# A change to a kernel

A Trainium2 kernel in raw Bass. Each change is traced through the code before it is run; then its result is given, and at the end why.

## The inputs

From the reference program:

~~~python
D_MODEL = 1024
BATCH = 1
SEQ = 256
DEPTH = 1
GRID_W = 64
CTX_LEN = 256
N_MIXERS = 2
MIXER_NA = 0
MIXER_CONV = 1
N_HEADS = 16
HEAD_DIM = D_MODEL // N_HEADS
WIN_ROWS = 8
WIN_COLS = 16
CONV_WIDTH = 31
N_EXPERTS = 32
TOP_K = 4
D_EXPERT = D_MODEL
SWIGLU_LIMIT = 7.0
SWIGLU_ALPHA = 1.702
EXPERT_BLOCK = 256
NORM_EPS = 1e-6
kernel_name = "hybrid_natten_conformer_moe_diffusion_block"
_drawn_inputs = setup_inputs
def setup_inputs(seed: int = 0) -> dict:
    key = jax.random.key(seed)
    ks = jax.random.split(key, 24)
    d, e, f = D_MODEL, N_EXPERTS, D_EXPERT
    n_na = len(range(MIXER_NA, DEPTH, N_MIXERS))
    n_conv = len(range(MIXER_CONV, DEPTH, N_MIXERS))
    nrm = lambda k, shp, s: jax.random.normal(k, shp, jnp.float32) * s
    return {
        'x': nrm(ks[0], (BATCH, SEQ, d), 1.0),
        'c': nrm(ks[1], (BATCH, d), 1.0),
        'ctx': nrm(ks[2], (BATCH, CTX_LEN, d), 1.0),
        'c_ctx': nrm(ks[3], (d,), 1.0),
        'w_ada': nrm(ks[4], (DEPTH, d, 6 * d), 0.5 * d ** -0.5),
        'b_ada': nrm(ks[5], (DEPTH, 6 * d), 0.01),
        'norm_g': 1.0 + nrm(ks[6], (DEPTH, 4, d), 0.1),
        'w_qkv': nrm(ks[7], (n_na, d, 3 * d), d ** -0.5),
        'w_o': nrm(ks[8], (n_na, d, d), d ** -0.5),
        'rpb': nrm(ks[9], (n_na, N_HEADS, 2 * WIN_ROWS - 1, 2 * WIN_COLS - 1), 0.1),
        'w_pw1': nrm(ks[10], (n_conv, d, 2 * d), d ** -0.5),
        'b_pw1': nrm(ks[11], (n_conv, 2 * d), 0.01),
        'w_dw': nrm(ks[12], (n_conv, CONV_WIDTH, d), CONV_WIDTH ** -0.5),
        'b_dw': nrm(ks[13], (n_conv, d), 0.01),
        'cn_g': 1.0 + nrm(ks[14], (n_conv, d), 0.1),
        'cn_b': nrm(ks[15], (n_conv, d), 0.01),
        'w_pw2': nrm(ks[16], (n_conv, d, d), d ** -0.5),
        'b_pw2': nrm(ks[17], (n_conv, d), 0.01),
        'w_router': nrm(ks[18], (DEPTH, d, e), d ** -0.5),
        'b_router': nrm(ks[19], (DEPTH, e), 0.01),
        'w_gu': nrm(ks[20], (DEPTH, e, d, 2 * f), d ** -0.5),
        'b_gu': nrm(ks[21], (DEPTH, e, 2 * f), 0.01),
        'w_down': nrm(ks[22], (DEPTH, e, f, d), f ** -0.5),
        'b_down': nrm(ks[23], (DEPTH, e, d), 0.01),
    }
def setup_inputs(seed=0):
    import zlib
    import numpy as np
    out = dict(_drawn_inputs(seed))
    spreads = {}
    factors = {'rpb': 3.64, 'b_router': 2.826, 'b_gu': 8.0, 'b_down': 8.0}
    for name, (base, spread) in spreads.items():
        noise = np.random.default_rng([zlib.crc32(name.encode()), seed]).standard_normal(out[name].shape)
        drawn = base * np.exp(spread * noise) if base else spread * noise
        out[name] = __import__('jax').numpy.asarray(drawn.astype(out[name].dtype))
    for name, factor in factors.items():
        out[name] = (out[name] * factor).astype(out[name].dtype)
    return out
~~~

## The kernel

This version passes the check below. Parts that the changes do not touch are left out, as marked.

~~~python
from contextlib import ExitStack
import concourse.bass as bass
from concourse import mybir
F32 = mybir.dt.float32
BF16 = mybir.dt.bfloat16
I32 = mybir.dt.int32
U32 = mybir.dt.uint32
ALU = mybir.AluOpType
ACT = mybir.ActivationFunctionType
AX = mybir.AxisListType
P = 128
D = 1024
KC = D // P
SEQ = 256
CTX = 256
TT = SEQ // P
TA = (SEQ + CTX) // P
KEYS = SEQ + CTX
HEADS = 16
HD = D // HEADS
GRID_W = 64
WIN_ROWS, WIN_COLS = 8, 16
RPB_R, RPB_C = 2 * WIN_ROWS - 1, 2 * WIN_COLS - 1
ROWS = SEQ // GRID_W
BROWS = ROWS + 2
E = 32
TOPK = 4
EPS = 1e-6
LIMIT = 7.0
ALPHA = 1.702
MASKED = -1e30
SLOTS = 64
BANK = 512
GU = 2 * D
UNIT = GU
UNITS = 12
UC = D // P
RING = 4
def build(nc, x, c_cols, ctx, w_ada, b_ada_cols, b_ada, norm_cols, norm_g, w_qkv, w_o, rpb,
          w_router, b_router, w_gu, b_gu, w_down, b_down, out):
    with ExitStack() as stack:
        def sb(name, shape, dt=F32):
            return stack.enter_context(nc.sbuf_tensor(name, shape, dt))
        def sem(name):
            return stack.enter_context(nc.semaphore(name))
        psum = stack.enter_context(nc.psum_tensor("psum", [P, 8, BANK], F32))
# ... lines 47 to 63 left out
        acc = parena[:, 12 * D:14 * D].rearrange("p (t n) -> p t n", t=TT)
        h2T = parena[:, 2 * D:4 * D].rearrange("p (k n) -> p k n", k=KC)
        bd_sb = parena[0:E, 12 * D:13 * D]
        eq, geq = (parena[:, 13 * D + i * 256:13 * D + (i + 1) * 256]
                   .rearrange("p (t k e) -> p t k e", t=TT, k=TOPK) for i in range(2))
        x_sb = sb("x_sb", [P, TT, D])
        h2 = sb("h2", [P, TT, D])
# ... lines 71 to 73 left out
        work = sb("work", [P, 6 * D])
# ... lines 75 to 79 left out
        square = work[:, 5 * D:6 * D]
        scaled = work[:, 3 * D:5 * D].rearrange("p (t n) -> p t n", t=TT)
        probsT = [a.rearrange("p (k n) -> p k n", k=TA) for a in (work[:, 5 * D:6 * D], parena[:, 0:D])]
        xg_sb, gate_sb, up_sb, sig_sb, hid_sb, y_sb = (work[:, i * BANK:(i + 1) * BANK] for i in range(6))
        xgT, hidT = (work[:, i * BANK:(i + 1) * BANK].rearrange("p (c h s) -> p c h s", c=KC // 2, h=2)
                     for i in (6, 7))
        sel = work[:, 8 * BANK:8 * BANK + TT * SLOTS].rearrange("p (t s) -> p t s", t=TT)
        sel_gate = work[:, 9 * BANK:9 * BANK + TT * 2 * SLOTS].rearrange("p (t c s) -> p t c s", t=TT, c=2)
        selT = work[:, 10 * BANK:10 * BANK + SEQ]
        bgu_raw = ring2[0:3 * E, :]
        bgu3 = sb("bgu3", [3 * E, GU], BF16)
        expert_no = sb("expert_no", [3 * E, 1])
        pick = sb("pick", [3 * E, SLOTS], BF16)
        wr_sb = sb("wr_sb", [P, KC, E])
        br_sb = sb("br_sb", [P, E])
        ident = sb("ident", [P, P])
        flip = sb("flip", [P, P])
        before = sb("before", [P, P])
        ones = sb("ones", [P, P])
        slot_no = sb("slot_no", [P, SEQ])
# ... lines 100 to 106 left out
        ss = sb("ss", [P, 12])
# ... lines 108 to 125 left out
        pos = sb("pos", [P, TT, E])
        nblk = sb("nblk", [1, E])
        one_row = sb("one_row", [1, E])
        cum = sb("cum", [1, E + 1])
        first_block = sb("first_block", [1, E + 1], I32)
# ... lines 131 to 138 left out
        squares, vars_ready, std_ready, rstd_ready, xn_ready = (
            sem(n) for n in ("squares", "vars_ready", "std_ready", "rstd_ready", "xn_ready"))
# ... lines 141 to 159 left out
        units_used, sel_ready, selT_ps, selT_sb = (
            sem(n) for n in ("units_used", "sel_ready", "selT_ps", "selT_sb"))
        xg_ps, xg_sb_ready, gu_ps, swiglu, sig_ready = (
            sem(n) for n in ("xg_ps", "xg_sb_ready", "gu_ps", "swiglu", "sig_ready"))
        xgT_ps, xgT_sb, hidT_ps, hidT_sb = (sem(n) for n in ("xgT_ps", "xgT_sb", "hidT_ps", "hidT_sb"))
        y_ps, y_ready, comb_ps, comb_taken = (
            sem(n) for n in ("y_ps", "y_ready", "comb_ps", "comb_taken"))
        fin_step, fin_ready = sem("fin_step"), sem("fin_ready")
        block = stack.enter_context(nc.Block())
        N_CONST = 12
        COUNTED = UNITS - 2
        XG, TURN, GATE, UP, YB, COMB, SELB = 0, 1, 2, 3, 4, 5, 7
        def unit_at(third, u):
            third, n = (third + u // 6) % 3, u % 6
            arena = parena if third == 2 else warena
            base = 0 if third == 2 else third * 6 * UNIT
            return arena[:, base + n * UNIT:base + (n + 1) * UNIT]
        def load_unit(sp, e, third, u):
            ex = bass.ds(e, 1)
            if u < KC:
                src = w_gu[ex, u * P:(u + 1) * P, :].rearrange("o p n -> (o p) n")
                dst = unit_at(third, u)
            else:
                f = 2 * (u - KC)
                src = w_down[ex, f * P:(f + 2) * P, :].rearrange("o (c p) n -> (o p) c n", c=2)
                dst = unit_at(third, u).rearrange("p (c n) -> p c n", c=2)
            sp.dma_start(dst, src).then_inc(unit_in[u], 16)
        def wait_unit_used(sp, u, blocks):
            if u == KC - 1:
                sp.wait_ge(gu_ps, 2 * blocks)
            elif u == UNITS - 1:
                sp.wait_ge(y_ps, blocks)
            else:
                sp.wait_ge(units_used, COUNTED * blocks + (u + 1 if u < KC else u))
        @block.sync
        def _(sp):
# ... lines 196 to 203 left out
            for b in range(6):
                if b >= 2:
                    sp.wait_ge(ada_used, 2 * (b - 1))
                sp.dma_start(qkv_blk[b], wq[:, :, b * BANK:(b + 1) * BANK]).then_inc(qkv_in[b], 16)
            sp.wait_ge(proj_ps, 8)
            for i in range(4):
# ... lines 210 to 216 left out
            sp.dma_start(wr_sb[:], w_router[0].rearrange("(k p) e -> p k e", p=P)).then_inc(tables_in, 16)
            sp.dma_start(br_sb[:], b_router.to_broadcast([P, E])).then_inc(tables_in, 16)
            sp.wait_ge(proj_ps, 16)
            sp.dma_start(wo_sb, w_o[0].rearrange("(k p) n -> p k n", p=P)).then_inc(wo_in, 16)
# ... lines 221 to 224 left out
            for part in range(3):
                sp.dma_start(bgu_raw[part * E:(part + 1) * E, :], b_gu).then_inc(bgu_in, 16)
            sp.wait_ge(scores_ps, HEADS)
            for u in range(KC, UNITS):
# ... lines 229 to 236 left out
                sp.wait_ge(unit_in[u], 16)
                load_unit(sp, 1, 2, u)
            def load_expert(e, third, units):
                before_last = sp.value_load(first_block[0:1, bass.ds(e - 1, 1)], min_val=0, max_val=4 * E)
                last = sp.value_load(first_block[0:1, bass.ds(e, 1)], min_val=1, max_val=4 * E)
                for u in units:
                    if u < 6:
                        wait_unit_used(sp, u + 6, before_last)
                    else:
                        wait_unit_used(sp, u - 6, last)
                    sp.wait_ge(unit_in[u], landed)
                    load_unit(sp, e, third, u)
                sp.reg_add(landed, landed, 16)
# ... lines 250 to 256 left out
            for t in range(TT):
                sp.wait_ge(fin_ready, t + 1)
                sp.dma_start(out[0, t * P:(t + 1) * P, :], h2[:, t, :]).then_inc(out_done, 16)
            sp.wait_ge(out_done, 16 * TT)
        @block.gpsimd
        def _(pool):
            made = 0
            def make(ins):
                nonlocal made
                made += 1
                ins.then_inc(const_ready, 1)
                pool.wait_ge(const_ready, made)
# ... lines 269 to 285 left out
            for i in range(4 * KC):
# ... lines 287 to 290 left out
                if i >= RING:
                    last = i - RING
                    pool.wait_ge(ada_step, (KC + 1) * (last // KC) + last % KC + 1)
                pool.dma_start(ring[i % RING], w_ada[0, k * P:(k + 1) * P, (2 + cb) * D:(3 + cb) * D]) \
                    .then_inc(ring_in[i % RING], 16)
# ... lines 296 to 315 left out
            def part_of(ins):
                nonlocal split
                split += 1
                ins.then_inc(bgu_step, 1)
                pool.wait_ge(bgu_step, split)
# ... lines 321 to 328 left out
        def _(pe):
            pe.wait_ge(const_ready, N_CONST)
            pe.wait_ge(silu_ready, 2)
            def turn_tokens(k):
                if k == 0:
                    pe.wait_ge(xn_ready, TA)
                if k >= 4:
                    pe.wait_ge(xT_dve if k % 2 == 0 else xT_act, k // 2 - 1)
                for t in range(TA):
                    mm = pe.transpose(psum[:, k % 4, t * P:(t + 1) * P], xn[:, t, k * P:(k + 1) * P], ident[:])
                mm.then_inc(xT_ps, 1)
# ... lines 340 to 353 left out
            def ada_sum(cb):
                pe.wait_ge(ada_step, (KC + 1) * (cb + 1))
                if cb >= 1:
                    pe.wait_ge(rows_ready, cb)
                for h in range(2):
                    mm = pe.matmul(psum[:, 6 + h, :], ones[:], ada_acc[:, h * BANK:(h + 1) * BANK],
                                   start=True, stop=True)
                mm.then_inc(ada_sum_ps, 1)
# ... lines 362 to 402 left out
            def turn_probs(h):
                pe.wait_ge(norm_ready, h + 1)
                if h >= 1:
                    pe.wait_ge(probsT_sb, h)
                for k in range(TA):
                    for t in range(TT):
                        o = (k % 2) * SEQ + t * P
                        mm = pe.transpose(psum[:, 4 + k // 2, o:o + P], probs[h % 2][:, t, k * P:(k + 1) * P], ident[:])
                mm.then_inc(probsT_ps, 1)
            def values(j):
                pe.wait_ge(probsT_sb, 2 * j + 2)
                if j < 2:
                    pe.wait_ge(rows_ready, 4)
                else:
                    pe.wait_ge(oT_ready, j - 1)
                for k in range(TA):
                    for o in range(2):
                        h = 2 * j + o
                        mm = pe.matmul(psum[o * HD:(o + 1) * HD, 6 + j % 2, 0:SEQ], v_sb[:, k, h * HD:(h + 1) * HD],
                                       probsT[o][:, k, :], start=(k == 0), stop=(k == TA - 1))
                mm.then_inc(pv_ps, 1)
# ... lines 424 to 439 left out
            for k in range(KC):
                if k >= 4:
                    pe.wait_ge(h2T_dve if k % 2 == 0 else h2T_act, k // 2 - 1)
                for t in range(TT):
                    mm = pe.transpose(psum[:, k % 4, t * P:(t + 1) * P], h2[:, t, k * P:(k + 1) * P], ident[:])
# ... lines 445 to 457 left out
            pe.matmul(psum[:, 5, 2 * E:3 * E], ones[:], member[:, 0, :], start=True, stop=False)
            pe.matmul(psum[:, 5, 2 * E:3 * E], ones[:], member[:, 1, :], start=False, stop=True).then_inc(pos_ps, 1)
            pe.wait_ge(gates_ready, TT)
            for t in range(TT):
# ... lines 462 to 467 left out
                    mm = pe.matmul(psum[:, 2 * t + h, :], gatesT[:, t * P:(t + 1) * P],
                                   bd_sb[:, h * BANK:(h + 1) * BANK], start=True, stop=True)
            mm.then_inc(bdown_ps, 1)
            def combine(g, n):
                t, h = n // 2, n % 2
                if n == 0:
                    pe.wait_ge(y_ready, g + 1)
                    pe.wait_ge(selT_sb, g + 1)
                pe.wait_ge(comb_taken, 4 * g + n + 3)
                half = slice(h * SLOTS, (h + 1) * SLOTS)
                pe.matmul(psum[:, COMB + h, :], selT[half, t * P:(t + 1) * P], y_sb[half, :],
                          start=True, stop=True).then_inc(comb_ps, 1)
            pe.wait_ge(blocks_ready, 1)
            pe.wait_ge(bgu_step, 6)
            pe.wait_ge(comb_taken, 4)
            def expert(e, third):
                unit = [unit_at(third, u) for u in range(UNITS)]
                g_first = pe.value_load(first_block[0:1, bass.ds(e, 1)], min_val=0, max_val=4 * E)
                g_end = pe.value_load(first_block[0:1, bass.ds(e + 1, 1)], min_val=1, max_val=4 * E)
                with pe.Fori(g_first, g_end) as g:
                    pe.wait_ge(sel_ready, g + 1)
                    pe.wait_ge(selT_sb, g + 1)
                    for t in range(TT):
                        mm = pe.transpose(psum[:, SELB, t * P:(t + 1) * P],
                                          sel_gate[:, t].rearrange("p c s -> p (c s)"), ident[:])
                    mm.then_inc(selT_ps, 1)
                    for t in range(TT):
                        for h in range(2):
                            mm = pe.matmul(psum[h * SLOTS:(h + 1) * SLOTS, XG, :], sel[:, t, :],
                                           h2[:, t, h * BANK:(h + 1) * BANK], start=(t == 0), stop=(t == TT - 1))
                    mm.then_inc(xg_ps, 1)
                    combine(g, 0)
                    pe.wait_ge(xg_sb_ready, g + 1)
                    for c in range(KC // 2):
                        mm = pe.transpose(psum[:, TURN, c * P:(c + 1) * P], xg_sb[:, c * P:(c + 1) * P], ident[:])
                    mm.then_inc(xgT_ps, 1)
                    combine(g, 1)
                    for b in range(2):
                        for h in range(2):
                            c0 = b * D + h * BANK
                            pe.matmul(psum[h * SLOTS:(h + 1) * SLOTS, GATE + b, :], pick[:], bgu3[:, c0:c0 + BANK],
                                      start=True, stop=False)
                    pe.wait_ge(xgT_sb, g + 1)
                    for k in range(KC):
                        pe.wait_ge(unit_in[k], 16 * e + 16)
                        for b in range(2):
                            for h in range(2):
                                c0 = b * D + h * BANK
                                mm = pe.matmul(psum[h * SLOTS:(h + 1) * SLOTS, GATE + b, :], xgT[:, k % 4, k // 4, :],
                                               unit[k][:, c0:c0 + BANK], start=False, stop=(k == KC - 1))
                            if k == KC - 1:
                                mm.then_inc(gu_ps, 1)
                        if k < KC - 1:
                            mm.then_inc(units_used, 1)
                    combine(g, 2)
                    combine(g, 3)
                    pe.wait_ge(swiglu, 4 * g + 4)
                    for c in range(KC // 2):
                        mm = pe.transpose(psum[:, TURN, c * P:(c + 1) * P], hid_sb[:, c * P:(c + 1) * P], ident[:])
                    mm.then_inc(hidT_ps, 1)
                    pe.wait_ge(hidT_sb, g + 1)
                    for f in range(KC):
                        if f % 2 == 0:
                            pe.wait_ge(unit_in[KC + f // 2], 16 * e + 16)
                        for h in range(2):
                            mm = pe.matmul(psum[h * SLOTS:(h + 1) * SLOTS, YB, :], hidT[:, f % 4, f // 4, :],
                                           unit[KC + f // 2][:, (f % 2) * D + h * BANK:(f % 2) * D + (h + 1) * BANK],
                                           start=(f == 0), stop=(f == KC - 1))
                        if f == KC - 1:
                            mm.then_inc(y_ps, 1)
                        elif f % 2 == 1:
                            mm.then_inc(units_used, 1)
            with pe.Fori(0, E // 3) as i:
                for r in range(3):
                    expert(pe.snap(3 * i + r), 2 * r % 3)
            for e in range(E - E % 3, E):
                expert(e, 2 * e % 3)
            total = pe.value_load(first_block[0:1, E:E + 1], min_val=1, max_val=4 * E)
            for n in range(4):
                combine(total, n)
        @block.scalar
        def _(act):
            act.wait_ge(consts_in, 48)
            act.activation(csig[:], c_sb[:], ACT.Sigmoid).then_inc(csig_ready, 1)
            for t in range(TA):
# ... lines 553 to 557 left out
                if t > 0:
                    act.wait_ge(squares, t)
                act.activation(square, src, ACT.Square, accum_out=ss[:, t:t + 1]).then_inc(squares, 1)
            def deviation(n, lo, hi):
                act.wait_ge(vars_ready, n)
                act.activation(std[:, lo:hi], var[:, lo:hi], ACT.Sqrt).then_inc(std_ready, 1)
            deviation(1, 0, TA)
            for k in range(1, KC, 2):
                act.wait_ge(xT_ps, k + 1)
                act.copy(hT[:, k, :], psum[:, k % 4, :]).then_inc(xT_act, 1)
            act.wait_ge(xT_act, KC // 2)
            act.wait_ge(a1_ready, 2)
# ... lines 570 to 574 left out
            for n in range(24):
# ... lines 576 to 583 left out
                ins.then_inc(proj_sb, 1)
            def take_heads(j):
                act.wait_ge(pv_ps, j + 1)
                act.copy(oT[:, j, :], psum[:, 6 + j % 2, 0:SEQ]).then_inc(oT_ready, 1)
            for h in range(HEADS):
                act.wait_ge(negmax_ready, h + 1)
# ... lines 590 to 593 left out
                for t in range(TT):
                    act.activation(probs[h % 2][:, t, :], psum[:, 2 * (h % 2) + t, :], ACT.Exp,
                                   bias=negmax[:, h, t:t + 1],
                                   accum_out=psumexp[:, h, t:t + 1]).then_inc(probs_ready, 1)
                if h >= 3 and h % 2 == 1:
                    take_heads((h - 3) // 2)
            take_heads(KC - 1)
            for t in range(TT):
                act.wait_ge(attn_out_ps, t + 1)
                act.wait_ge(squares, TA + t)
                act.activation(square, psum[:, 4 + 2 * t:6 + 2 * t, :].rearrange("p b n -> p (b n)"), ACT.Square,
                               accum_out=ss[:, 4 + t:5 + t]).then_inc(squares, 1)
            deviation(2, 4, 6)
            for t in range(TT):
                act.wait_ge(x1_ready, t + 1)
                act.wait_ge(squares, TA + 2 + t)
                act.activation(square, x_sb[:, t, :], ACT.Square, accum_out=ss[:, 6 + t:7 + t]).then_inc(squares, 1)
            deviation(3, 6, 8)
            for k in range(1, KC, 2):
                act.wait_ge(h2T_ps, k + 1)
                act.copy(h2T[:, k, :], psum[:, k % 4, 0:SEQ]).then_inc(h2T_act, 1)
            act.wait_ge(route, 1)
            for t in range(TT):
                act.activation(e4[:, t, :], top8[:, t, 0:TOPK], ACT.Exp, bias=ntop[:, t:t + 1],
                               accum_out=e4s[:, t:t + 1]).then_inc(top_exp, 1)
            act.wait_ge(blocks_ready, 1)
            act.wait_ge(bdown_ps, 1)
            for t in range(TT):
                for h in range(2):
                    act.copy(acc[:, t, h * BANK:(h + 1) * BANK], psum[:, 2 * t + h, :]).then_inc(comb_taken, 1)
            turned = psum[:, TURN, :].rearrange("p (c h s) -> p c h s", c=KC // 2, h=2)
            with act.Fori(0, E) as e:
                g_first = act.value_load(first_block[0:1, bass.ds(e, 1)], min_val=0, max_val=4 * E)
                g_end = act.value_load(first_block[0:1, bass.ds(e + 1, 1)], min_val=1, max_val=4 * E)
                with act.Fori(g_first, g_end) as g:
                    act.wait_ge(xg_ps, g + 1)
                    act.copy(xg_sb, psum[:, XG, :]).then_inc(xg_sb_ready, 1)
                    act.wait_ge(xgT_ps, g + 1)
                    act.copy(xgT, turned).then_inc(xgT_sb, 1)
                    act.wait_ge(swiglu, 4 * g + 1)
                    act.activation(sig_sb, gate_sb, ACT.Sigmoid, scale=ALPHA).then_inc(sig_ready, 1)
                    act.wait_ge(hidT_ps, g + 1)
                    act.copy(hidT, turned).then_inc(hidT_sb, 1)
                    act.wait_ge(y_ps, g + 1)
                    act.copy(y_sb, psum[:, YB, :]).then_inc(y_ready, 1)
            for t in range(TT):
                act.wait_ge(fin_step, t + 1)
                act.wait_ge(squares, TA + 4 + t)
                act.activation(square, acc[:, t, :], ACT.Square, accum_out=ss[:, 8 + t:9 + t]).then_inc(squares, 1)
            deviation(4, 8, 10)
        @block.vector
        def _(dve):
            def inverse_deviation(n, n_squares, lo, hi):
                dve.wait_ge(squares, n_squares)
                dve.tensor_scalar(var[:, lo:hi], ss[:, lo:hi], 1.0 / D, EPS, ALU.mult, ALU.add).then_inc(vars_ready, 1)
                dve.wait_ge(std_ready, n)
                dve.reciprocal(rstd[:, lo:hi], std[:, lo:hi]).then_inc(rstd_ready, 1)
                dve.wait_ge(rstd_ready, n)
# ... lines 652 to 656 left out
            for t in range(TA):
                src = x_sb[:, t, :] if t < TT else ctx_sb[:, t - TT, :]
                dve.tensor_scalar(xn[:, t, :], src, rstd[:, t:t + 1], None, ALU.mult).then_inc(xn_ready, 1)
            def take_tokens(k):
                dve.wait_ge(xT_ps, k + 1)
                dve.tensor_copy(hT[:, k, :], psum[:, k % 4, :]).then_inc(xT_dve, 1)
# ... lines 663 to 669 left out
            dve.tensor_tensor(ada[:].rearrange("p (b c) v -> p b c v", b=4), adaT,
                              bac[:].rearrange("p (b c) -> p b c", b=4).unsqueeze(3).to_broadcast([P, 4, 4, 2]),
                              ALU.add).then_inc(a1_ready, 1)
            dve.wait_ge(a1_ready, 1)
            dve.scalar_tensor_tensor(out=a1[:], in0=ada[:, KC:2 * KC, :], scalar=1.0,
                                     in1=ng0[:].unsqueeze(2).to_broadcast([P, KC, 2]),
                                     op0=ALU.add, op1=ALU.mult).then_inc(a1_ready, 1)
            dve.wait_ge(a1_ready, 2)
            dve.wait_ge(xT_dve, KC // 2)
            for v in range(2):
                for k in range(0, KC, 2):
                    half = hT[:, k, v * SEQ:(v + 1) * SEQ]
                    dve.tensor_scalar(half, half, a1[:, k, v:v + 1], ada[:, k, v:v + 1],
                                      ALU.mult, ALU.add).then_inc(hT_dve, 1)
            step = 0
            for cb in range(4):
# ... lines 686 to 740 left out
            for t in range(TT):
# ... lines 742 to 744 left out
                dve.wait_ge(res_step, t + 1)
                dve.tensor_tensor(x_sb[:, t, :], scaled[:, t, :], x_sb[:, t, :], ALU.add).then_inc(x1_ready, 1)
            inverse_deviation(3, TA + 4, 6, 8)
            dve.wait_ge(bgu_step, 6)
            for t in range(TT):
# ... lines 750 to 752 left out
                dve.wait_ge(res_step, TT + t + 1)
                dve.tensor_tensor(h2[:, t, :], scaled[:, t, :], sh2_row, ALU.add).then_inc(h2_ready, 1)
            for k in range(0, KC, 2):
                dve.wait_ge(h2T_ps, k + 1)
                dve.tensor_copy(h2T[:, k, :], psum[:, k % 4, 0:SEQ]).then_inc(h2T_dve, 1)
            steps = [1]
            def routed(ins):
                steps[0] += 1
                ins.then_inc(route_step, 1)
                dve.wait_ge(route_step, steps[0] - 1)
# ... lines 763 to 766 left out
            for t in range(TT):
                routed(dve.max(top8[:, t, :], logits[:, t, :]))
                routed(dve.max_index(idx8[:, t, :], top8[:, t, :], logits[:, t, :]))
            dve.tensor_scalar(ntop[:], top8[:, :, 0], -1.0, None, ALU.mult).then_inc(route, 1)
            routed(dve.tensor_copy(idxf[:], idx8[:]))
            for t in range(TT):
                routed(dve.tensor_tensor(eq[:, t], slot_no[:, 0:E].unsqueeze(1).to_broadcast([P, TOPK, E]),
                                         idxf[:, t, 0:TOPK].unsqueeze(2).to_broadcast([P, TOPK, E]), ALU.is_equal))
                dve.tensor_reduce(member[:, t, :], eq[:, t].rearrange("p k e -> p e k"), AX.X,
                                  ALU.add).then_inc(member_ready, 1)
            dve.wait_ge(top_exp, TT)
            routed(dve.reciprocal(e4r[:], e4s[:]))
            routed(dve.tensor_tensor(g4[:], e4[:], e4r[:].unsqueeze(2).to_broadcast([P, TT, TOPK]), ALU.mult))
            for t in range(TT):
                routed(dve.tensor_tensor(geq[:, t], eq[:, t], g4[:, t, :].unsqueeze(2).to_broadcast([P, TOPK, E]),
                                         ALU.mult))
                dve.tensor_reduce(gates[:, t, :], geq[:, t].rearrange("p k e -> p e k"), AX.X,
                                  ALU.add).then_inc(gates_ready, 1)
            dve.wait_ge(pos_ps, 1)
            dve.wait_ge(member_ready, TT)
            routed(dve.scalar_tensor_tensor(out=pos[:], in0=psum[:, 5, 0:TT * E].rearrange("p (t e) -> p t e", t=TT),
                                            scalar=1.0, in1=member, op0=ALU.add, op1=ALU.mult))
            routed(dve.tensor_scalar(pos[:], pos[:], -1.0, None, ALU.add))
            counts = psum[0:1, 5, 2 * E:3 * E]
            routed(dve.tensor_scalar(nblk[:], counts, float(SLOTS), 1.0, ALU.is_gt, ALU.add))
            for more in range(2, SEQ // SLOTS):
                routed(dve.scalar_tensor_tensor(out=nblk[:], in0=counts, scalar=float(more * SLOTS), in1=nblk[:],
                                                op0=ALU.is_gt, op1=ALU.add))
            routed(dve.memset(one_row[:], 1.0))
            routed(dve.memset(cum[:, 0:1], 0.0))
            routed(dve.tensor_tensor_scan(cum[:, 1:E + 1], one_row[:], nblk[:], 0.0, ALU.mult, ALU.add))
            routed(dve.tensor_copy(first_block[:], cum[:]))
            dve.wait_ge(gatesT_ps, 1)
            dve.tensor_copy(gatesT, psum[0:E, 6, 0:SEQ]).then_inc(gatesT_sb, 1)
            dve.memset(y_sb, 0.0).then_inc(y_ready, 1)
            dve.memset(selT, 0.0).then_inc(selT_sb, 1)
            dve.memset(one_row[:], 1.0).then_inc(units_used, COUNTED)
            dve.wait_ge(selT_sb, 1)
            dve.wait_ge(y_ready, 1)
            dve.wait_ge(route_step, steps[0] - 1)
            dve.memset(cum[:, 0:1], 0.0).then_inc(blocks_ready, 1)
            def add_rows(g, part):
                for n in part:
                    t, h = n // 2, n % 2
                    a = acc[:, t, h * BANK:(h + 1) * BANK]
                    dve.wait_ge(comb_ps, 4 * g + n + 1)
                    dve.wait_ge(comb_taken, 4 * g + n + 1)
                    dve.tensor_tensor(a, psum[:, COMB + h, :], a, ALU.add).then_inc(comb_taken, 1)
            with dve.Fori(0, E) as e:
                g_first = dve.value_load(first_block[0:1, bass.ds(e, 1)], min_val=0, max_val=4 * E)
                g_end = dve.value_load(first_block[0:1, bass.ds(e + 1, 1)], min_val=1, max_val=4 * E)
                with dve.Fori(g_first, g_end) as g:
                    j0 = nc.s_assert_within((g - g_first) * SLOTS, 0, SEQ - SLOTS,
                                            skip_runtime_bounds_check_because="an expert has at most SEQ / SLOTS blocks")
                    for t in range(TT):
                        dve.tensor_scalar(sel[:, t, :], slot_no[:, bass.ds(j0, SLOTS)], pos[:, t, bass.ds(e, 1)],
                                          None, ALU.is_equal)
                        dve.tensor_scalar(sel_gate[:, t], slot_no[:, bass.ds(j0, SLOTS)].unsqueeze(1)
                                          .to_broadcast([P, 2, SLOTS]), pos[:, t, bass.ds(e, 1)],
                                          gates[:, t, bass.ds(e, 1)], ALU.is_equal, ALU.mult)
                    dve.tensor_scalar(pick[:], expert_no[:].to_broadcast([3 * E, SLOTS]),
                                      slot_no[0:3 * E, bass.ds(e, 1)], None, ALU.is_equal).then_inc(sel_ready, 1)
                    add_rows(g, (0, 1))
                    dve.wait_ge(gu_ps, 2 * g + 1)
                    dve.tensor_scalar(gate_sb, psum[:, GATE, :], LIMIT, None, ALU.min).then_inc(swiglu, 1)
                    dve.wait_ge(gu_ps, 2 * g + 2)
                    dve.tensor_scalar(up_sb, psum[:, UP, :], LIMIT, -LIMIT, ALU.min, ALU.max).then_inc(swiglu, 1)
                    dve.wait_ge(sig_ready, g + 1)
                    dve.tensor_tensor(sig_sb, gate_sb, sig_sb, ALU.mult).then_inc(swiglu, 1)
                    dve.wait_ge(swiglu, 4 * g + 3)
                    dve.scalar_tensor_tensor(out=hid_sb, in0=up_sb, scalar=1.0, in1=sig_sb,
                                             op0=ALU.add, op1=ALU.mult).then_inc(swiglu, 1)
                    add_rows(g, (2, 3))
                    dve.wait_ge(selT_ps, g + 1)
                    dve.tensor_copy(selT, psum[:, SELB, 0:SEQ]).then_inc(selT_sb, 1)
            total = dve.value_load(first_block[0:1, E:E + 1], min_val=1, max_val=4 * E)
            add_rows(total, range(4))
            for t in range(TT):
                dve.wait_ge(comb_taken, 4 * total + 8)
                dve.memset(ntop[:, t:t + 1], 0.0).then_inc(fin_step, 1)
            inverse_deviation(4, TA + 6, 8, 10)
            for t in range(TT):
                dve.scalar_tensor_tensor(out=acc[:, t, :], in0=acc[:, t, :], scalar=rstd[:, 8 + t:9 + t],
                                         in1=g2_row[:], op0=ALU.mult, op1=ALU.mult).then_inc(fin_step, 1)
                dve.wait_ge(fin_step, TT + t + 1)
                dve.tensor_tensor(h2[:, t, :], acc[:, t, :], x_sb[:, t, :], ALU.add).then_inc(fin_ready, 1)
def kernel(**inputs):
    import numpy as np
    import concourse.bacc as bacc
    from concourse.bass_utils import run_bass_kernel_spmd as run
    a = {n: np.asarray(v) for n, v in inputs.items()}
    def cols(v):
        return np.ascontiguousarray(np.moveaxis(v.reshape(v.shape[:-1] + (-1, P)), -1, 0))
    host = {
# ... lines 861 to 880 left out
    for name, v in host.items():
        arrays[f"in_{name}"] = np.ascontiguousarray(v)
        args.append(nc.dram_tensor(f"in_{name}", v.shape, F32, kind="ExternalInput").ap())
    out = nc.dram_tensor("out_0", (1, SEQ, D), F32, kind="ExternalOutput").ap()
# ... lines 885 to 888 left out
~~~

## The check

Each version is built for the chip and then run in the instruction-level simulator with its race detector on. The run must end, and the outputs must be finite and agree with the reference within bounds. A version can fail by a data race, a semaphore race, a deadlock, NaN or inf, wrong values, a read of memory that it has not written, or a refusal by the build. The simulator fills memory that was never written with NaN and refuses most reads of bytes that still belong to an earlier tile.

## Change 1, to the kernel above

~~~diff
--- before.py
+++ after.py
@@ -29,7 +29,11 @@
 LIMIT = 7.0
 ALPHA = 1.702
 MASKED = -1e30
-SLOTS = 64
+SLOTS = 32
+PARTS = P // SLOTS
+PW = D // PARTS
+PC = PW // P
+BLOCKS = E + TOPK * SEQ // SLOTS
 BANK = 512
 GU = 2 * D
 UNIT = GU
@@ -80,11 +84,11 @@
         square = work[:, 5 * D:6 * D]
         scaled = work[:, 3 * D:5 * D].rearrange("p (t n) -> p t n", t=TT)
         probsT = [a.rearrange("p (k n) -> p k n", k=TA) for a in (work[:, 5 * D:6 * D], parena[:, 0:D])]
-        xg_sb, gate_sb, up_sb, sig_sb, hid_sb, y_sb = (work[:, i * BANK:(i + 1) * BANK] for i in range(6))
-        xgT, hidT = (work[:, i * BANK:(i + 1) * BANK].rearrange("p (c h s) -> p c h s", c=KC // 2, h=2)
+        xg_sb, gate_sb, up_sb, sig_sb, hid_sb, y_sb = (work[:, i * BANK:i * BANK + PW] for i in range(6))
+        xgT, hidT = (work[:, i * BANK:i * BANK + PW].rearrange("p (c q s) -> p c q s", c=PC, q=PARTS)
                      for i in (6, 7))
         sel = work[:, 8 * BANK:8 * BANK + TT * SLOTS].rearrange("p (t s) -> p t s", t=TT)
-        sel_gate = work[:, 9 * BANK:9 * BANK + TT * 2 * SLOTS].rearrange("p (t c s) -> p t c s", t=TT, c=2)
+        sel_gate = work[:, 9 * BANK:9 * BANK + TT * P].rearrange("p (t q s) -> p t q s", t=TT, q=PARTS)
         selT = work[:, 10 * BANK:10 * BANK + SEQ]
         bgu_raw = ring2[0:3 * E, :]
         bgu3 = sb("bgu3", [3 * E, GU], BF16)
@@ -166,9 +170,12 @@
             sem(n) for n in ("y_ps", "y_ready", "comb_ps", "comb_taken"))
         fin_step, fin_ready = sem("fin_step"), sem("fin_ready")
         block = stack.enter_context(nc.Block())
+        last_comb = (4, 0)
         N_CONST = 12
         COUNTED = UNITS - 2
-        XG, TURN, GATE, UP, YB, COMB, SELB = 0, 1, 2, 3, 4, 5, 7
+        XG_SEL, TURN, GATE_UP, YB, COMB = 0, 1, 2, 3, 4
+        xg_at, selT_at = psum[:, XG_SEL, 0:PW], psum[:, XG_SEL, PW:PW + SEQ]
+        turn_at, y_at = psum[:, TURN, 0:PW], psum[:, YB, 0:PW]
         def unit_at(third, u):
             third, n = (third + u // 6) % 3, u % 6
             arena = parena if third == 2 else warena
@@ -186,7 +193,7 @@
             sp.dma_start(dst, src).then_inc(unit_in[u], 16)
         def wait_unit_used(sp, u, blocks):
             if u == KC - 1:
-                sp.wait_ge(gu_ps, 2 * blocks)
+                sp.wait_ge(gu_ps, blocks)
             elif u == UNITS - 1:
                 sp.wait_ge(y_ps, blocks)
             else:
@@ -237,8 +244,8 @@
                 sp.wait_ge(unit_in[u], 16)
                 load_unit(sp, 1, 2, u)
             def load_expert(e, third, units):
-                before_last = sp.value_load(first_block[0:1, bass.ds(e - 1, 1)], min_val=0, max_val=4 * E)
-                last = sp.value_load(first_block[0:1, bass.ds(e, 1)], min_val=1, max_val=4 * E)
+                before_last = sp.value_load(first_block[0:1, bass.ds(e - 1, 1)], min_val=0, max_val=BLOCKS)
+                last = sp.value_load(first_block[0:1, bass.ds(e, 1)], min_val=1, max_val=BLOCKS)
                 for u in units:
                     if u < 6:
                         wait_unit_used(sp, u + 6, before_last)
@@ -468,71 +475,67 @@
                     mm = pe.matmul(psum[:, 2 * t + h, :], gatesT[:, t * P:(t + 1) * P],
                                    bd_sb[:, h * BANK:(h + 1) * BANK], start=True, stop=True)
             mm.then_inc(bdown_ps, 1)
-            def combine(g, n):
-                t, h = n // 2, n % 2
-                if n == 0:
+            def part_rows(q):
+                return slice(q * SLOTS, (q + 1) * SLOTS)
+            def combine(g, t, bank=COMB):
+                if t == 0:
                     pe.wait_ge(y_ready, g + 1)
                     pe.wait_ge(selT_sb, g + 1)
-                pe.wait_ge(comb_taken, 4 * g + n + 3)
-                half = slice(h * SLOTS, (h + 1) * SLOTS)
-                pe.matmul(psum[:, COMB + h, :], selT[half, t * P:(t + 1) * P], y_sb[half, :],
-                          start=True, stop=True).then_inc(comb_ps, 1)
+                if bank == COMB:
+                    pe.wait_ge(comb_taken, 2 * g + t + 2)
+                for q in range(PARTS):
+                    mm = pe.matmul(psum[:, bank + q, 0:PW], selT[part_rows(q), t * P:(t + 1) * P],
+                                   y_sb[part_rows(q), :], start=True, stop=True)
+                mm.then_inc(comb_ps, 1)
             pe.wait_ge(blocks_ready, 1)
             pe.wait_ge(bgu_step, 6)
-            pe.wait_ge(comb_taken, 4)
+            pe.wait_ge(comb_taken, TT)
+            gate_up = psum[:, GATE_UP, :].rearrange("p (b n) -> p b n", b=2)
+            def gate_and_up(rows, q):
+                return rows.rearrange("p (b n) -> p b n", b=2)[:, :, q * PW:(q + 1) * PW]
             def expert(e, third):
                 unit = [unit_at(third, u) for u in range(UNITS)]
-                g_first = pe.value_load(first_block[0:1, bass.ds(e, 1)], min_val=0, max_val=4 * E)
-                g_end = pe.value_load(first_block[0:1, bass.ds(e + 1, 1)], min_val=1, max_val=4 * E)
+                g_first = pe.value_load(first_block[0:1, bass.ds(e, 1)], min_val=0, max_val=BLOCKS)
+                g_end = pe.value_load(first_block[0:1, bass.ds(e + 1, 1)], min_val=1, max_val=BLOCKS)
                 with pe.Fori(g_first, g_end) as g:
                     pe.wait_ge(sel_ready, g + 1)
                     pe.wait_ge(selT_sb, g + 1)
                     for t in range(TT):
-                        mm = pe.transpose(psum[:, SELB, t * P:(t + 1) * P],
-                                          sel_gate[:, t].rearrange("p c s -> p (c s)"), ident[:])
+                        mm = pe.transpose(selT_at[:, t * P:(t + 1) * P],
+                                          sel_gate[:, t].rearrange("p q s -> p (q s)"), ident[:])
                     mm.then_inc(selT_ps, 1)
                     for t in range(TT):
-                        for h in range(2):
-                            mm = pe.matmul(psum[h * SLOTS:(h + 1) * SLOTS, XG, :], sel[:, t, :],
-                                           h2[:, t, h * BANK:(h + 1) * BANK], start=(t == 0), stop=(t == TT - 1))
+                        for q in range(PARTS):
+                            mm = pe.matmul(xg_at[part_rows(q), :], sel[:, t, :],
+                                           h2[:, t, q * PW:(q + 1) * PW], start=(t == 0), stop=(t == TT - 1))
                     mm.then_inc(xg_ps, 1)
                     combine(g, 0)
                     pe.wait_ge(xg_sb_ready, g + 1)
-                    for c in range(KC // 2):
-                        mm = pe.transpose(psum[:, TURN, c * P:(c + 1) * P], xg_sb[:, c * P:(c + 1) * P], ident[:])
+                    for c in range(PC):
+                        mm = pe.transpose(turn_at[:, c * P:(c + 1) * P], xg_sb[:, c * P:(c + 1) * P], ident[:])
                     mm.then_inc(xgT_ps, 1)
-                    combine(g, 1)
-                    for b in range(2):
-                        for h in range(2):
-                            c0 = b * D + h * BANK
-                            pe.matmul(psum[h * SLOTS:(h + 1) * SLOTS, GATE + b, :], pick[:], bgu3[:, c0:c0 + BANK],
-                                      start=True, stop=False)
+                    for q in range(PARTS):
+                        pe.matmul(gate_up[part_rows(q)], pick[:], gate_and_up(bgu3[:], q), start=True, stop=False)
                     pe.wait_ge(xgT_sb, g + 1)
                     for k in range(KC):
                         pe.wait_ge(unit_in[k], 16 * e + 16)
-                        for b in range(2):
-                            for h in range(2):
-                                c0 = b * D + h * BANK
-                                mm = pe.matmul(psum[h * SLOTS:(h + 1) * SLOTS, GATE + b, :], xgT[:, k % 4, k // 4, :],
-                                               unit[k][:, c0:c0 + BANK], start=False, stop=(k == KC - 1))
-                            if k == KC - 1:
-                                mm.then_inc(gu_ps, 1)
-                        if k < KC - 1:
-                            mm.then_inc(units_used, 1)
-                    combine(g, 2)
-                    combine(g, 3)
+                        for q in range(PARTS):
+                            mm = pe.matmul(gate_up[part_rows(q)], xgT[:, k % PC, k // PC, :],
+                                           gate_and_up(unit[k], q), start=False, stop=(k == KC - 1))
+                        mm.then_inc(units_used if k < KC - 1 else gu_ps, 1)
+                    combine(g, 1)
                     pe.wait_ge(swiglu, 4 * g + 4)
-                    for c in range(KC // 2):
-                        mm = pe.transpose(psum[:, TURN, c * P:(c + 1) * P], hid_sb[:, c * P:(c + 1) * P], ident[:])
+                    for c in range(PC):
+                        mm = pe.transpose(turn_at[:, c * P:(c + 1) * P], hid_sb[:, c * P:(c + 1) * P], ident[:])
                     mm.then_inc(hidT_ps, 1)
                     pe.wait_ge(hidT_sb, g + 1)
                     for f in range(KC):
                         if f % 2 == 0:
                             pe.wait_ge(unit_in[KC + f // 2], 16 * e + 16)
-                        for h in range(2):
-                            mm = pe.matmul(psum[h * SLOTS:(h + 1) * SLOTS, YB, :], hidT[:, f % 4, f // 4, :],
-                                           unit[KC + f // 2][:, (f % 2) * D + h * BANK:(f % 2) * D + (h + 1) * BANK],
-                                           start=(f == 0), stop=(f == KC - 1))
+                        for q in range(PARTS):
+                            c0 = (f % 2) * D + q * PW
+                            mm = pe.matmul(y_at[part_rows(q), :], hidT[:, f % PC, f // PC, :],
+                                           unit[KC + f // 2][:, c0:c0 + PW], start=(f == 0), stop=(f == KC - 1))
                         if f == KC - 1:
                             mm.then_inc(y_ps, 1)
                         elif f % 2 == 1:
@@ -542,9 +545,9 @@
                     expert(pe.snap(3 * i + r), 2 * r % 3)
             for e in range(E - E % 3, E):
                 expert(e, 2 * e % 3)
-            total = pe.value_load(first_block[0:1, E:E + 1], min_val=1, max_val=4 * E)
-            for n in range(4):
-                combine(total, n)
+            total = pe.value_load(first_block[0:1, E:E + 1], min_val=1, max_val=BLOCKS)
+            for t in range(TT):
+                combine(total, t, last_comb[t])
         @block.scalar
         def _(act):
             act.wait_ge(consts_in, 48)
@@ -619,15 +622,15 @@
             act.wait_ge(blocks_ready, 1)
             act.wait_ge(bdown_ps, 1)
             for t in range(TT):
-                for h in range(2):
-                    act.copy(acc[:, t, h * BANK:(h + 1) * BANK], psum[:, 2 * t + h, :]).then_inc(comb_taken, 1)
-            turned = psum[:, TURN, :].rearrange("p (c h s) -> p c h s", c=KC // 2, h=2)
+                act.copy(acc[:, t, :], psum[:, 2 * t:2 * t + 2, :].rearrange("p b n -> p (b n)")) \
+                    .then_inc(comb_taken, 1)
+            turned = turn_at.rearrange("p (c q s) -> p c q s", c=PC, q=PARTS)
             with act.Fori(0, E) as e:
-                g_first = act.value_load(first_block[0:1, bass.ds(e, 1)], min_val=0, max_val=4 * E)
-                g_end = act.value_load(first_block[0:1, bass.ds(e + 1, 1)], min_val=1, max_val=4 * E)
+                g_first = act.value_load(first_block[0:1, bass.ds(e, 1)], min_val=0, max_val=BLOCKS)
+                g_end = act.value_load(first_block[0:1, bass.ds(e + 1, 1)], min_val=1, max_val=BLOCKS)
                 with act.Fori(g_first, g_end) as g:
                     act.wait_ge(xg_ps, g + 1)
-                    act.copy(xg_sb, psum[:, XG, :]).then_inc(xg_sb_ready, 1)
+                    act.copy(xg_sb, xg_at).then_inc(xg_sb_ready, 1)
                     act.wait_ge(xgT_ps, g + 1)
                     act.copy(xgT, turned).then_inc(xgT_sb, 1)
                     act.wait_ge(swiglu, 4 * g + 1)
@@ -635,11 +638,11 @@
                     act.wait_ge(hidT_ps, g + 1)
                     act.copy(hidT, turned).then_inc(hidT_sb, 1)
                     act.wait_ge(y_ps, g + 1)
-                    act.copy(y_sb, psum[:, YB, :]).then_inc(y_ready, 1)
+                    act.copy(y_sb, y_at).then_inc(y_ready, 1)
             for t in range(TT):
                 act.wait_ge(fin_step, t + 1)
                 act.wait_ge(squares, TA + 4 + t)
-                act.activation(square, acc[:, t, :], ACT.Square, accum_out=ss[:, 8 + t:9 + t]).then_inc(squares, 1)
+                act.activation(h2[:, t, :], acc[:, t, :], ACT.Square, accum_out=ss[:, 8 + t:9 + t]).then_inc(squares, 1)
             deviation(4, 8, 10)
         @block.vector
         def _(dve):
@@ -788,10 +791,12 @@
                                             scalar=1.0, in1=member, op0=ALU.add, op1=ALU.mult))
             routed(dve.tensor_scalar(pos[:], pos[:], -1.0, None, ALU.add))
             counts = psum[0:1, 5, 2 * E:3 * E]
-            routed(dve.tensor_scalar(nblk[:], counts, float(SLOTS), 1.0, ALU.is_gt, ALU.add))
-            for more in range(2, SEQ // SLOTS):
-                routed(dve.scalar_tensor_tensor(out=nblk[:], in0=counts, scalar=float(more * SLOTS), in1=nblk[:],
-                                                op0=ALU.is_gt, op1=ALU.add))
+            begun = geq[0:1].rearrange("p t k e -> p (t k e)").rearrange("p (e n) -> p e n", e=E)
+            routed(dve.tensor_tensor(begun, counts.unsqueeze(2).to_broadcast([1, E, SEQ // SLOTS]),
+                                     slot_no[0:1, 0:SEQ:SLOTS].unsqueeze(1).to_broadcast([1, E, SEQ // SLOTS]),
+                                     ALU.is_gt))
+            routed(dve.tensor_reduce(nblk[:], begun, AX.X, ALU.add))
+            routed(dve.tensor_scalar(nblk[:], nblk[:], 1.0, None, ALU.max))
             routed(dve.memset(one_row[:], 1.0))
             routed(dve.memset(cum[:, 0:1], 0.0))
             routed(dve.tensor_tensor_scan(cum[:, 1:E + 1], one_row[:], nblk[:], 0.0, ALU.mult, ALU.add))
@@ -805,16 +810,15 @@
             dve.wait_ge(y_ready, 1)
             dve.wait_ge(route_step, steps[0] - 1)
             dve.memset(cum[:, 0:1], 0.0).then_inc(blocks_ready, 1)
-            def add_rows(g, part):
-                for n in part:
-                    t, h = n // 2, n % 2
-                    a = acc[:, t, h * BANK:(h + 1) * BANK]
-                    dve.wait_ge(comb_ps, 4 * g + n + 1)
-                    dve.wait_ge(comb_taken, 4 * g + n + 1)
-                    dve.tensor_tensor(a, psum[:, COMB + h, :], a, ALU.add).then_inc(comb_taken, 1)
+            def add_rows(g, t, bank=COMB):
+                a = acc[:, t, :].rearrange("p (q n) -> p q n", q=PARTS)
+                dve.wait_ge(comb_ps, 2 * g + t + 1)
+                dve.wait_ge(comb_taken, 2 * g + t + 1)
+                dve.tensor_tensor(a, psum[:, bank:bank + PARTS, 0:PW], a, ALU.add) \
+                    .then_inc(comb_taken, 1)
             with dve.Fori(0, E) as e:
-                g_first = dve.value_load(first_block[0:1, bass.ds(e, 1)], min_val=0, max_val=4 * E)
-                g_end = dve.value_load(first_block[0:1, bass.ds(e + 1, 1)], min_val=1, max_val=4 * E)
+                g_first = dve.value_load(first_block[0:1, bass.ds(e, 1)], min_val=0, max_val=BLOCKS)
+                g_end = dve.value_load(first_block[0:1, bass.ds(e + 1, 1)], min_val=1, max_val=BLOCKS)
                 with dve.Fori(g_first, g_end) as g:
                     j0 = nc.s_assert_within((g - g_first) * SLOTS, 0, SEQ - SLOTS,
                                             skip_runtime_bounds_check_because="an expert has at most SEQ / SLOTS blocks")
@@ -822,27 +826,26 @@
                         dve.tensor_scalar(sel[:, t, :], slot_no[:, bass.ds(j0, SLOTS)], pos[:, t, bass.ds(e, 1)],
                                           None, ALU.is_equal)
                         dve.tensor_scalar(sel_gate[:, t], slot_no[:, bass.ds(j0, SLOTS)].unsqueeze(1)
-                                          .to_broadcast([P, 2, SLOTS]), pos[:, t, bass.ds(e, 1)],
+                                          .to_broadcast([P, PARTS, SLOTS]), pos[:, t, bass.ds(e, 1)],
                                           gates[:, t, bass.ds(e, 1)], ALU.is_equal, ALU.mult)
                     dve.tensor_scalar(pick[:], expert_no[:].to_broadcast([3 * E, SLOTS]),
                                       slot_no[0:3 * E, bass.ds(e, 1)], None, ALU.is_equal).then_inc(sel_ready, 1)
-                    add_rows(g, (0, 1))
-                    dve.wait_ge(gu_ps, 2 * g + 1)
-                    dve.tensor_scalar(gate_sb, psum[:, GATE, :], LIMIT, None, ALU.min).then_inc(swiglu, 1)
-                    dve.wait_ge(gu_ps, 2 * g + 2)
-                    dve.tensor_scalar(up_sb, psum[:, UP, :], LIMIT, -LIMIT, ALU.min, ALU.max).then_inc(swiglu, 1)
+                    add_rows(g, 0)
+                    dve.wait_ge(gu_ps, g + 1)
+                    dve.tensor_scalar(gate_sb, psum[:, GATE_UP, 0:PW], LIMIT, None, ALU.min).then_inc(swiglu, 1)
+                    dve.tensor_scalar(up_sb, psum[:, GATE_UP, PW:2 * PW], LIMIT, -LIMIT, ALU.min, ALU.max).then_inc(swiglu, 1)
                     dve.wait_ge(sig_ready, g + 1)
                     dve.tensor_tensor(sig_sb, gate_sb, sig_sb, ALU.mult).then_inc(swiglu, 1)
                     dve.wait_ge(swiglu, 4 * g + 3)
                     dve.scalar_tensor_tensor(out=hid_sb, in0=up_sb, scalar=1.0, in1=sig_sb,
                                              op0=ALU.add, op1=ALU.mult).then_inc(swiglu, 1)
-                    add_rows(g, (2, 3))
+                    add_rows(g, 1)
                     dve.wait_ge(selT_ps, g + 1)
-                    dve.tensor_copy(selT, psum[:, SELB, 0:SEQ]).then_inc(selT_sb, 1)
-            total = dve.value_load(first_block[0:1, E:E + 1], min_val=1, max_val=4 * E)
-            add_rows(total, range(4))
-            for t in range(TT):
-                dve.wait_ge(comb_taken, 4 * total + 8)
+                    dve.tensor_copy(selT, selT_at).then_inc(selT_sb, 1)
+            total = dve.value_load(first_block[0:1, E:E + 1], min_val=1, max_val=BLOCKS)
+            for t in range(TT):
+                add_rows(total, t, last_comb[t])
+                dve.wait_ge(comb_taken, 2 * total + 3 + t)
                 dve.memset(ntop[:, t:t + 1], 0.0).then_inc(fin_step, 1)
             inverse_deviation(4, TA + 6, 8, 10)
             for t in range(TT):
~~~

### Trace

1. The diff, hunk by hunk.
- Constants: SLOTS 64→32, PARTS=4, PW=256, PC=2, BLOCKS=32+1024/32=64.
- `work` views: six row buffers and `xgT`/`hidT` shrink to 256 columns; `sel_gate` is (t q s).
- PSUM map: XG_SEL 0 (xg columns 0:256, selT 256:512), TURN 1, GATE_UP 2, YB 3, COMB 4 to 7.
- Sync: `gu_ps` counts one per block; `value_load` maxima become BLOCKS.
- PE: `combine(g, t, bank)` makes four K=32 matmuls; `comb_ps` and `comb_taken` count two per block; four column parts replace two halves.
- ACT: two copies into `acc`; last squares go to `h2`.
- DVE: `nblk` from `begun` (over `geq`), `add_rows(g, t, bank)`, selT copy from bank 0, split tail.

2. Block count. `begun` compares counts with `slot_no[0:1, 0:SEQ:SLOTS]` = 0,32,...,224, so the sum is ceil(count/32). Count 0 gives 0, raised to 1 by `ALU.max`; 33 gives 2; 256 gives 8. The total is at most 32 + 32 = 64 = BLOCKS. `j0` reaches 224, and 224+32=256 fits `slot_no`. The view of `geq[0:1]` holds 2·4·32=256 = 32·8 elements. Only one input is PSUM, which the Vector engine allows.

3. Does `begun` overwrite `geq` too early? Its last reader is the gates reduce for t=1, on the same DVE queue. Two `routed` ops on `pos` stand between, and each is waited on. The Trainium skill's TensorE page calls DVE strict FIFO, so those completions follow the reduce. `acc` overlays the same bytes, but ACT writes it only after `blocks_ready`, which follows `dve.wait_ge(route_step, steps[0] - 1)`. No overlap.

4. Layout arithmetic. `xg_sb` row q*32+s, column c*128+j is feature q*256+c*128+j, chunk k=2q+c. After the transpose `xgT[:, k % PC, k // PC, :]` picks c=k%2, q=k//2. For k=5: c=1, q=2, feature 640+j, correct. `hidT` matches with f. `gate_and_up(rows, q)` takes columns q*256 of gate and 1024+q*256 of up, giving [.,2,256]; `gate_up` rows are [32,2,256], one full bank. Down uses `(f % 2) * D + q * PW`. `combine` sends part q to bank+q, and `add_rows` reads [P,4,256] into `acc` as (q n). The values line up.

5. Operand legality. Outputs start at partitions 0, 32, 64, 96 and row tiles of `selT`/`y_sb` at the same; these are the allowed tile positions. Could row tiles collide in one bank? In `combine` row tile q writes bank+q alone, one bank each. Free size is at most 512 fp32. Reading four banks in one DVE instruction is permitted on this chip.

6. Accumulation bits in bank 0. The selT transposes (columns 256:512) come before the xg groups. Then `start=(t == 0)` for q=0..3 clears bits in quadrant q only, so no part clears another's sum. The clears touch bits, not data, so selT data survives until DVE reads it. In bank 2 the bias matmul opens each quadrant once and k=0..7 add; bank 3 opens at f=0. The parts occupy separate quadrants, so interleaving loses nothing.

7. Concurrent use of bank 0. ACT reads xg after `xg_ps`; PE goes on to banks 4-7, then waits `xg_sb_ready`. DVE reads selT_at after `gu_ps, g + 1`, which lies beyond both xg matmuls and ACT's copy. PE's next transposes wait `selT_sb, g + 1` for the new g: at g=1 that is 2, the initial memset plus the first copy. Ordered on every side.

8. Banks 1 to 3. TURN: hid transposes follow `xgT_sb`; next xg transposes follow `hidT_sb`. GATE_UP: rewritten after PE waited `swiglu, 4 * g + 4`, past both DVE reads. DVE now waits the single `gu_ps`, so its gate read cannot meet PE's writing of up. YB: next y matmuls need `hidT_sb`, issued by ACT after its y copy. All are closed.

9. Comb counts. ACT gives 2. `combine(0,0)` needs 2; `add_rows(0,0)` makes 3; `combine(0,1)` needs 3; `add_rows(0,1)` makes 4; `combine(1,0)` needs 4. At g=20: 42, then 43. Every combine finds its four banks emptied. `add_rows` waits `comb_taken` 2g+t+1, exactly the previous write of `acc[:, t]` (the ACT copy at g=0). Could the shared semaphore be ambiguous? PE waits `comb_taken, TT` before any `comb_ps`, so both ACT increments precede all DVE ones.

10. Deadlock? `combine(g,1)` needs `add_rows(g,0)`, which DVE does before waiting `gu_ps`. `add_rows(g,1)` needs `comb_ps` 2g+2, issued before PE waits `swiglu`, and by then DVE has finished hid. `combine(g+1,0)` needs only that add. No cycle.

11. SBUF reuse. `selT` is rewritten after `add_rows(g,1)`, whose `comb_ps` covers PE's reads. `y_sb` is rewritten after `y_ps`, past `combine(g,1)`. `sel`, `sel_gate` and `pick` for g+1 are written after `gu_ps` and `selT_ps` of g. Clear of races.

12. Weight ring. `units_used` still gets 7+3=10 per block plus the initial 10. Unit 7 waits `gu_ps, blocks`: one per block, so last use is covered. Unit 11 keeps `y_ps`. No stale count of `2 * blocks` remains.

13. Tail. `combine(total, 1, 0)` writes banks 0-3 without a `comb_taken` wait. Readers there: selT (`selT_sb` total+1 awaited at t=0), y and older ACT copies (`y_ready` total+1, ACT in order), gate/up (`swiglu`). `add_rows(total,0)` reads banks 4-7 meanwhile. The waits 2·total+3 and 2·total+4 are the exact counts after each add.

14. Squares in the tail. ACT squares `acc[:, 0, :]` while PE may still read `selT` at `work[:, 10 * BANK:...]`. The old `square` covers those bytes, but the output is now `h2[:, t, :]`. PE's last h2 reads ended before `xg_ps`. DVE rewrites `h2` after `squares` reaches 4+6=10. Reads of `acc` t=0 do not touch DVE's write of t=1. That hazard is avoided.

15. Weighing: no fault surfaced. The riskiest access is PE's unthrottled write of banks 0-3 in the last combine, closed by `pe.wait_ge(y_ready, g + 1)` and `pe.wait_ge(selT_sb, g + 1)`; next is the shared bank 0, closed by `dve.wait_ge(gu_ps, g + 1)`. Residual doubt lies with builder acceptance of the stepped slice and the 3-D matmul operands. The forecast is a pass.

Verdict before the run: it passes the check (chance of passing: 87 in 100).

### Result

The version passed the check.

## Why change 1 passed

A near version failed with a data race:

~~~text
RaceCondition: Single-core race (core 0)
WRITE(work) without proper synchronization with prior op READ(work) which is PE instruction #4834, but this WRITE is only synchronized with PE instructions through #4833.
Prior Instruction I-2280 :  PE Matmult out=[dt.float32@psum_set:[[4096, 128], [1, 256]]] in=[dt.float32@work_set+2560:[[6144, 32], [1, 256]], dt.float32@work_set+5248:[[6144, 32], [1, 128]]] start_tensor_calc=True stop_tensor_calc=True tile_size=(32, 128) tile_position=(0, 0) 
[cut]
~~~

From that version to this one:

~~~diff
--- before.py
+++ after.py
@@ -643,5 +643,5 @@
                 act.wait_ge(fin_step, t + 1)
                 act.wait_ge(squares, TA + 4 + t)
-                act.activation(square, acc[:, t, :], ACT.Square, accum_out=ss[:, 8 + t:9 + t]).then_inc(squares, 1)
+                act.activation(h2[:, t, :], acc[:, t, :], ACT.Square, accum_out=ss[:, 8 + t:9 + t]).then_inc(squares, 1)
             deviation(4, 8, 10)
         @block.vector
~~~

The easiest place to break was the split tail. DVE now releases `fin_step` for t=0 after `add_rows(total, 0, ...)` alone. ACT can then square `acc[:, 0, :]` while PE is still in `combine(total, 1, 0)`, which reads `selT` and `y_sb`.

The old output `square` is `work[:, 5 * D:6 * D]`, columns 5120 to 6143. `selT` starts at 10·512 = 5120 and covers 5120 to 5375.

The line that keeps it right writes to `h2[:, t, :]` instead. PE's last `h2` reads precede the last `xg_ps`, on which ACT has waited. DVE rewrites `h2` only after `squares` reaches 10.

The near version differs only in writing to `square`. In its message, the prior read `work_set+5248` is `selT` at 5120+128, the t=1 half, on 32 partitions. `work_set+2560` is `y_sb`, and the output is bank 0. That is part 0 of `combine(total, 1, 0)`. The write is synchronized through #4833, and the read is #4834. The message as printed does not name the writer; it is likely ACT's t=0 square.

Before the change, `square` was protected by `dve.wait_ge(comb_taken, 4 * total + 8)`, which followed all four final adds. The deciding rule, from the message, is that an engine's write needs a wait covering every earlier read of its bytes by another engine.

On a chip. No chip run of this version is shown, and a pass in the simulator leaves that open.

The trace in hindsight. The forecast was right. Step 14 decided it: it places `selT` under the old `square` bytes, sees that PE may still be reading them, and credits the move to `h2[:, t, :]`. The near version's run confirms that hazard. No conclusion is found false, but step 10 says too much in "`combine(g+1,0)` needs only that add": it also waits for `y_ready` and `selT_sb` at g+2, which ACT's y copy and DVE's selT copy of block g supply, so there is still no cycle. Recounted: `comb_taken` needs 42 and 43 at g=20, the tail counts are 2·total+3 and 2·total+4, `units_used` gains 7+3=10 a block, and `squares` ends at 10. Step 15 ranks the writes of banks 0-3 as riskiest, though the near fault lay in step 14's reuse. The pass settles its doubt about the builder: the stepped slice and the 3-D matmul operands were accepted.

To carry over. When a final wait is split so that a later stage starts per part, check every scratch buffer that stage writes for aliases which the remaining parts still read, including reads by a third engine.
